# A change to a kernel

A Trainium2 kernel in Tile. Each change is traced through the code before it is run; then its result is given, and at the end why.

## The inputs

From the reference program:

~~~python
D_MODEL = 1024
BATCH = 1
SEQ = 256
DEPTH = 1
GRID_W = 64
CTX_LEN = 256
GLA_HEADS = 4
GLA_DK = 64
GLA_DV = 128
GLA_WIDTH = GLA_HEADS * GLA_DV
GATE_RANK = 16
GATE_NORMALIZER = 16.0
CHUNK = 64
POOL_WINDOWS = (2, 4, 8, 16)
POOL_GROUP = 128
POOL_WIDTH = POOL_GROUP * len(POOL_WINDOWS)
MIX_WIDTH = GLA_WIDTH + POOL_WIDTH
Q_COLS = GLA_HEADS * GLA_DK
K_COLS = GLA_HEADS * GLA_DK
V_COLS = GLA_WIDTH
G_COLS = GLA_WIDTH
A_COLS = 2 * GATE_RANK
P_COLS = POOL_WIDTH
OFF_K = Q_COLS
OFF_V = OFF_K + K_COLS
OFF_G = OFF_V + V_COLS
OFF_A = OFF_G + G_COLS
OFF_P = OFF_A + A_COLS
IN_COLS = OFF_P + P_COLS
N_GROUPS = 4
EXPERTS_PER_GROUP = 8
N_EXPERTS = N_GROUPS * EXPERTS_PER_GROUP
TOP_K_INNER = 2
D_EXPERT = 256
EPS = 1e-6
Q_BLOCK = 128
ROPE_THETA = 10000.0
GN_EPS = 1e-5
NEG_BIG = -1e30
A_HEADS = 8
A_HEAD_DIM = 64
IDX_HEADS = 8
IDX_DIM = 64
TOPK_MAX = 256
A_WIDTH = A_HEADS * A_HEAD_DIM
R_HEADS = 4
R_QK_DIM = 128
R_V_DIM = 256
R_WIDTH = R_HEADS * R_V_DIM
D_FF = 2816
def setup_inputs(seed=0):
    out = dict(first_inputs(seed))
    for name, value in second_inputs(seed + 1).items():
        if name != "x":
            out[name + "_2"] = value
    return out
def setup_inputs(seed=0):
    import zlib
    import numpy as np
    out = dict(_drawn_inputs(seed))
    spreads = {}
    factors = {'gla_norm_g': 2.784,
     'pool_scale': 3.337,
     'ffn1_norm_2': 4.737,
     'mix_norm_2': 2.789,
     'ret_gn_2': 6.997,
     'ffn2_norm_2': 5.49,
     'ple_norm_2': 8.0}
    for name, (base, spread) in spreads.items():
        noise = np.random.default_rng([zlib.crc32(name.encode()), seed]).standard_normal(out[name].shape)
        drawn = base * np.exp(spread * noise) if base else spread * noise
        out[name] = __import__('jax').numpy.asarray(drawn.astype(out[name].dtype))
    for name, factor in factors.items():
        out[name] = (out[name] * factor).astype(out[name].dtype)
    return out
~~~

## The kernel

This version passes the check below. Parts that the changes do not touch are left out, as marked.

~~~python
from contextlib import ExitStack, contextmanager
import numpy as np
import concourse.bass as bass
import concourse.tile as tile
from concourse import mybir
from concourse._compat import with_exitstack
F32 = mybir.dt.float32
F32R = mybir.dt.float32r
I32 = mybir.dt.int32
BF16 = mybir.dt.bfloat16
AF = mybir.ActivationFunctionType
ALU = mybir.AluOpType
AX = mybir.AxisListType
PSUM = bass.MemoryType.PSUM
P = 128
D = 1024
KD = 8
NE = 32
NU = 11
CAP = 32
NEG = -1e30
GONE = -3e38
TWO_PI_A = 6.28125
TWO_PI_B = float(np.float32(2 * np.pi - 6.28125))
TWO_PI_C = float(2 * np.pi - 6.28125 - float(np.float32(2 * np.pi - 6.28125)))
PI_SAFE = 3.1415925
def shape_constants():
    k = np.arange(P)[:, None]
    m = np.arange(P)[None, :]
    same = (k // 64) == (m // 64)
    blocks = [
# ... lines 32 to 34 left out
        np.concatenate([k // 64 == m[:, 0:32], k // 64 == m[:, 0:32] - 2, np.tile(np.arange(1, 33)[None, :], (P, 1)),
# ... lines 36 to 44 left out
    def window(n, w):
        lo = w // 2
        hi = w - 1 - lo
        i = np.arange(n)
        a, b = np.clip(i - lo, 0, n), np.clip(i + hi + 1, 0, n)
        mat = (i[None, :] >= a[:, None]) & (i[None, :] < b[:, None])
        return mat / (b - a)[:, None]
# ... lines 52 to 71 left out
def body(ctx: ExitStack, tc: tile.TileContext, I, out, dbg=None):
    nc = tc.nc
    mm = nc.tensor.matmul
    V, S, G = nc.vector, nc.scalar, nc.gpsimd
    cp = ctx.enter_context(tc.tile_pool(name="cp", bufs=1))
    xp = ctx.enter_context(tc.tile_pool(name="xp", bufs=1))
    gp4 = ctx.enter_context(tc.tile_pool(name="gp4", bufs=11))
    gp2 = ctx.enter_context(tc.tile_pool(name="gp2", bufs=7))
    gp1 = ctx.enter_context(tc.tile_pool(name="gp1", bufs=6))
    sp = ctx.enter_context(tc.tile_pool(name="sp", bufs=2))
    psa = ctx.enter_context(tc.tile_pool(name="psa", bufs=4, space=PSUM))
    psb = ctx.enter_context(tc.tile_pool(name="psb", bufs=4, space=PSUM))
    ends = {"left": ctx.enter_context(ExitStack()), "right": ctx.enter_context(ExitStack())}
    kinds, turn_of = {}, {}
    SHAPES = {"g4": ([P, 1024], F32), "raw": ([P, 2048], F32), "hi": ([P, 1024], F32R), "lo": ([P, 1024], F32R), "mw": ([P, 3, 512], F32)}
    def weight_pools(side, *pools):
        ends[side].close()
        for kind in SHAPES:
            kinds[kind] = [x for x in kinds.get(kind, []) if x[0] != side]
            turn_of[kind] = 0
        for kind, bufs in pools:
            name = f"{kind}{side[0]}{sum(x[0] == side for x in kinds[kind])}"
            pool = ends[side].enter_context(tc.tile_pool(name=name, bufs=bufs, side=side, reuse_waits="tile"))
            kinds[kind] += [(side, pool)] * bufs
    def weight(kind, name=None, dt=None):
        of = kinds[kind]
        pool = of[turn_of[kind] % len(of)][1]
        turn_of[kind] += 1
        shape, dt0 = SHAPES[kind]
        return pool.tile(shape, dt or dt0, tag=kind, name=name or kind)
    def t4x(name, dt=F32):
        return weight("g4", name, dt)
    weight_pools("left", ("raw", 3), ("hi", 4), ("lo", 4), ("g4", 3))
    weight_pools("right", ("raw", 2), ("hi", 2), ("lo", 2))
    def acc():
        return psa.tile([P, 512], F32, tag="acc", name="acc")
    def bank():
        return psb.tile([P, 512], F32, tag="mm", name="mm")
    def small(n, name, bufs=2, dt=F32):
        return sp.tile([P, n], dt, tag=name, name=name, bufs=bufs)
    def t4(name, dt=F32):
        return gp4.tile([P, 1024], dt, tag="g4", name=name)
    def t2(name, dt=F32):
        return gp2.tile([P, 512], dt, tag="g2", name=name)
    def t1(name, dt=F32):
        return gp1.tile([P, 256], dt, tag="g1", name=name)
    def blocks(name, n, dt=F32, x=0):
        tiles = [(t4x if i < x else t4)(f"{name}{i}", dt).rearrange("p (a b) -> p a b", b=256) for i in range((n + 3) // 4)]
        return [tiles[k // 4][:, k % 4, :] for k in range(n)], tiles
    def blocks2(name, n, x=0):
        tiles = [(t4x if i < x else t4)(f"{name}{i}", F32R).rearrange("p (a i b) -> p a i b", a=2, i=2) for i in range(n // 2)]
        return [tiles[k // 2][:, k % 2] for k in range(n)]
    def show(name, ap):
        if dbg is not None and name in dbg:
            nc.sync.dma_start(dbg[name], ap)
    def v2(ap):
        return ap.rearrange("p (a b) -> p a b", a=2)
    def v4(ap):
        return ap.rearrange("p (a b) -> p a b", a=4)
    def load(src, a, b):
        t = weight("raw")
        v = t[:, : a * b].rearrange("p (a b) -> p a b", a=a)
        nc.sync.dma_start(v, src)
        return v
    behind = []
    @contextmanager
    def after(instructions):
        with ExitStack() as order:
            for i in instructions:
                order.enter_context(tc.issue_after(i.ins))
            yield
    def split(raw):
        a, b = raw.shape[1], raw.shape[2]
        hi = weight("hi")
        lo = weight("lo")
        h = hi[:, : a * b].rearrange("p (a b) -> p a b", a=a)
        l = lo[:, : a * b].rearrange("p (a b) -> p a b", a=a)
        with after(behind):
            split_act(h, l, raw)
        return h, l
    def kxn(w, k0, nk, c0, n):
        return load(w[k0 * P:(k0 + nk) * P, c0:c0 + n].rearrange("(k p) f -> p k f", p=P), nk, n)
    def split_act(hi, lo, src):
        S.copy(hi, src)
        return V.tensor_tensor(lo, src, hi.bitcast(F32), op=ALU.subtract)
    newton = []
    def rsqrt(ss, n, scale, eps, name, ss2=None):
        v, z, t = (small(n, name + x, 4) for x in "vzt")
        f1 = -float(np.cbrt(2.0 * scale ** 0.5))
        f0 = -((-f1 * 8.0 / 3.0) ** 0.2)
        if ss2 is not None:
            if eps:
                V.tensor_scalar(v, ss, ss2, eps / scale, op0=ALU.add, op1=ALU.add)
            else:
                V.tensor_tensor(v, ss, ss2, op=ALU.add)
        elif eps:
            V.tensor_scalar(v, ss, eps / scale, None, op0=ALU.add)
        else:
            v = ss
        bits = 0x5F3759DF - float(np.log2(-f0)) * 2.0 ** 23 - 2.0 ** 31
        V.tensor_scalar(z.bitcast(I32), v.bitcast(I32), -0.5, bits, op0=ALU.mult, op1=ALU.add)
        for f in (f0, f1):
            if n == 1:
                V.tensor_scalar(t, z, v, z, op0=ALU.mult, op1=ALU.mult)
            else:
                V.tensor_tensor(t, z, v, op=ALU.mult)
                V.tensor_tensor(t, t, z, op=ALU.mult)
            if f == f0:
                V.scalar_tensor_tensor(t, t, 10.0 / 3.0 / (f * f), t, op0=ALU.subtract, op1=ALU.mult)
                V.scalar_tensor_tensor(z, t, 5.0 / f ** 4, z, op0=ALU.add, op1=ALU.mult)
            else:
                newton[:] = [V.scalar_tensor_tensor(z, t, 3.0 / (f * f), z, op0=ALU.subtract, op1=ALU.mult)]
        return z
    def rms(xt):
        ss = small(2, "rmsss", 4)
        junk = gp2.tile([P, 1024], BF16, tag="g2", name="junk")
        for i in range(2):
            c = slice(i * 512, (i + 1) * 512)
            S.activation(junk[:, c], xt[:, c], AF.Square, accum_out=ss[:, i:i + 1])
        return rsqrt(ss[:, 0:1], 1, 1.0 / D, 1e-6, "rms", ss[:, 1:2])
    def row_bcast(dst, row, n):
        nc.sync.dma_start(dst, bass.AP(tensor=row.tensor, offset=row.offset, ap=[[0, P], [1, n]]))
        return dst
    cst = cp.tile([P, 4, P], F32, name="cst")
# ... lines 196 to 198 left out
    LF, LB, SF, SB, AFW = (tri[:, i * P:(i + 1) * P] for i in range(5))
# ... lines 200 to 207 left out
    xres = xp.tile([P, 2, D], F32, name="xres")
    xT2 = xp.tile([P, KD, 2, 256], F32R, name="xT2")
    xTh, xTl = xT2[:, :, 0, :], xT2[:, :, 1, :]
    cstr = cp.tile([P, 3, P], F32R, name="cstr")
    identr, onesr, strictr = (cstr[:, i, :] for i in range(3))
    CI = cp.tile([P, 2, 32], F32R, name="CI")
    vT = cp.tile([P, 44], F32, name="vT")
    sT = cp.tile([P, KD, 32], F32, name="sT")
# ... lines 216 to 239 left out
    def tok_panel(lhs, w, c0, n, skip=(0, 0), between=None):
        pa = [(acc(), acc()) for _ in lhs]
        for kh in range(2):
            tok_mm(pa, lhs, w, c0, n, 0, KD - 1, kh, skip)
            if between:
                between()
        return pa
    def col_block(raw, x2, nk):
        hi, lo = split(raw)
        pb = bank()
        for k in range(nk):
            mm(pb, hi[:, k, :], x2[k], start=k == 0, stop=False, skip_group_check=True)
        for k in range(nk):
            mm(pb[:, 0:256], lo[:, k, :], x2[k][:, 0:256], start=False, stop=k == nk - 1, skip_group_check=True)
        return pb
    def halves(dst, pb):
        S.copy(dst, pb[:, 256:512])
        V.tensor_tensor(dst, dst, pb[:, 0:256], op=ALU.add)
    def down(w, nk, hh, hl, order=None, between=None):
        pa = [[acc() for _ in range(2)] for _ in range(2)]
        order = order or list(range(0, nk, 2))
        seq = [k + kk for k in order for kk in range(2)]
        def step(k, t, hi, lo, ns=(0, 1)):
            c = slice(t * P, (t + 1) * P)
            for n in ns:
                mm(pa[t][n], hh[k][:, c], hi[:, 0, n * 512:(n + 1) * 512], start=k == seq[0], stop=False)
            for n in ns:
                mm(pa[t][n], hl[k][:, c], hi[:, 0, n * 512:(n + 1) * 512], start=False, stop=False)
            for n in ns:
                mm(pa[t][n], hh[k][:, c], lo[:, 0, n * 512:(n + 1) * 512], start=False, stop=k == seq[-1])
        late = []
        for k0 in order:
            if between and k0 == order[len(order) // 2]:
                between()
            raw = kxn(w, k0, 2, 0, D)
            for kk in range(2):
                parts = split(raw[:, kk:kk + 1, :])
                step(k0 + kk, 0, *parts)
                if k0 + kk in seq[-4:]:
                    late.append((k0 + kk, parts))
                else:
                    step(k0 + kk, 1, *parts)
        for n in range(2):
            for k, parts in late:
                step(k, 1, *parts, ns=(n,))
        return pa
    def ffn_pair(wg, wu, c0, hh, hl, k0):
        rg, ru = kxn(wg, 0, 8, c0[0], 256), kxn(wu, 0, 8, c0[1], 256)
        for m in range(2):
            sg, su = t1("ffsg"), t1("ffsu")
            for dst, raw in ((sg, rg), (su, ru)):
                halves(dst, col_block(raw[:, :, m * P:(m + 1) * P], xT2_, KD))
            S.activation(sg, sg, AF.Silu)
            V.tensor_tensor(sg, sg, su, op=ALU.mult)
            split_act(hh[k0 + m], hl[k0 + m], sg)
# ... lines 295 to 298 left out
    def ada_load(k, c0, nk, n):
        return kxn(I["w_ada"][0], k, nk, c0, n)
# ... lines 301 to 306 left out
    def ada_row(pa, w, k, nch):
        for j in range(nch):
            mm(pa[32 * j:32 * j + 32, :], sT[:, k, :], w[:, 512 * j:512 * j + 512], start=k == 0, stop=False)
    def ada_end(pa, j0, nch):
        for j in range(nch):
            sel = ident[:12, j0 + j:j0 + j + 1].to_broadcast([12, 32])
            mm(pa[32 * j:32 * j + 32, :], sel, b12, start=False, stop=True)
        row = t2("modrow")
        S.copy(row[:32 * nch, :], pa[:32 * nch, :])
        return row
    def ada_wide(j):
        part = t4x("ada")
        G.memset(part, 0.0)
        nc.sync.dma_start(part[0:1, :], I["b_ada"][0:1, j * D:(j + 1) * D])
        return part
    def ada_step(part, j, k2):
        w = load(I["w_ada"][0, 2 * k2 * P:(2 * k2 + 2) * P, j * D:(j + 1) * D].rearrange("(k p) f -> p k f", p=P), 2, D)
        for kk in range(2):
            V.scalar_tensor_tensor(part, w[:, kk, :], sT[:, 2 * k2 + kk, 0:1], part, op0=ALU.mult, op1=ALU.add)
    def spread(part, add=None, mul=None):
        for n in range(2):
            c = slice(n * 512, (n + 1) * 512)
            pb = bank()
            mm(pb, ones, part[:, c], start=True, stop=True)
            if mul is None:
                S.copy(part[:, c], pb)
            else:
                V.scalar_tensor_tensor(part[:, c], pb, add, mul[:, c], op0=ALU.add, op1=ALU.mult)
    wa = t1("wa").rearrange("p (k f) -> p k f", f=32)
    wd = t2("wd")[:65, :]
    V.memset(wd, 0.0)
    def norm_T(src, name):
        xn = [t4("xn"), t4("xn")]
        dst, tiles = blocks(name, KD)
        rr = [rms(src[t]) for t in range(2)]
# ... lines 342 to 370 left out
    modT = cp.tile([P, 4, 4, 2], F32, name="modT")
    V.tensor_copy(modT, pt.rearrange("p (s j c) -> p j s c", s=4, c=32)[:, :, :, 0:2])
    modT = modT.rearrange("p j s v -> p (j s) v")
    gaT = cp.tile([P, KD, 2], F32, name="gaT")
# ... lines 375 to 378 left out
    for src, tiles, v, hs, ls in ((cT, cTt, 1, cTht, cTlt),
                                  (xT, xTt, 0, [xTh[:, 0:4, :], xTh[:, 4:8, :]], [xTl[:, 0:4, :], xTl[:, 4:8, :]])):
# ... lines 381 to 390 left out
    def gate_load():
        return [kxn(I["w_ada"][0], 4 * (k2 % 2) + 2 * (k2 // 2), 2, 5 * D, D) for k2 in range(4)]
    grow = cp.tile([P, 512], F32, name="grow")
# ... lines 394 to 434 left out
        V.tensor_tensor(la[i], la[i], lt[i], op=ALU.subtract)
# ... lines 436 to 441 left out
    def sums(o, terms):
        n = 2 * len(terms)
        for i, (mask, x, c) in enumerate((m, x, c) for m, both, c in terms for x in both):
            mm(o, mask, x[:, c], start=i == 0, stop=i == n - 1)
# ... lines 446 to 448 left out
    def ada_some(n=None):
        for _ in range(next(ada_share) if n is None else n):
            if steps:
                j, k2 = steps.pop(0)
                if k2 == 0:
                    wide[j] = ada_wide(j)
                ada_step(wide[j], j, k2)
# ... lines 456 to 470 left out
    F_, B_ = slice(0, 256), slice(256, 512)
# ... lines 472 to 493 left out
    dec = cp.tile([P, 2, 2, 4], F32, name="dec")
# ... lines 495 to 502 left out
    for t in range(2):
        pb = bank()
        pc = bank()
        for d, (inc, rest) in enumerate(((LF, SF), (LB, SB))):
            c = slice(256 * d, 256 * d + 256)
            sums(pb[:, c], [(inc, lax[t], c)])
            sums(pc[:, c], [(rest, lax[t], c)])
        S.activation(eb[:, t], v2(pb), AF.Exp, scale=1.0 / 16.0)
        S.activation(enb[:, t], v2(pb), AF.Exp, scale=-1.0 / 16.0)
        S.activation(est[:, t], v2(pc), AF.Exp, scale=1.0 / 16.0)
    for t in range(2):
        qb_ = qk[:, t, None, 0:256].to_broadcast([P, 2, 256])
# ... lines 515 to 519 left out
    kbT = v4(t4("kbT"))
    for src, dst in ((eb, qbT), (enb, kbT)):
        for t in range(2):
            pb = bank()
            for u in range(4):
                nc.tensor.transpose(pb[:, u * P:(u + 1) * P], src[:, t, u // 2, (u % 2) * P:(u % 2) * P + P], ident)
            S.copy(dst[:, :, t * P:(t + 1) * P], v4(pb))
    gate_moe(gate_load())
# ... lines 528 to 540 left out
    for t in range(2):
        for d, mask in ((0, LF), (1, LB)):
            w = sc[t][d] = v4(t2("sc"))
            G.memset(w, 0.0)
            pe, po = bank(), bank()
            for h in range(4):
                r = slice((h % 2) * 64, (h % 2) * 64 + 64)
                o = (pe, po)[h % 2][:, (h // 2) * P:(h // 2 + 1) * P]
                mm(o, kbT[r, 2 * d + h // 2, t * P:(t + 1) * P], qbT[r, 2 * d + h // 2, t * P:(t + 1) * P],
                   start=True, stop=True)
            w4 = w.rearrange("p (a b) c -> p a b c", b=2)
            for b, pb in ((0, pe), (1, po)):
                V.copy_predicated(w4[:, :, b, :], mask[:, None, :].to_broadcast([P, 2, P]).bitcast(I32),
                                  v2(pb[:, 0:256]))
        V.tensor_tensor(sc[t][0], sc[t][0], sc[t][1], op=ALU.add)
    catT, catt = blocks("catT", KD)
    cah, caht = blocks("cah", KD, F32R)
    cal, calt = blocks("cal", KD, F32R)
    pp = tok_panel((xL,), w_in, 1568, 512, (0, 0), ada_some)
    p_ = v2(t4("p_"))
# ... lines 561 to 563 left out
    wp = v4(t2("wp"))
    nc.sync.dma_start(wp, I["w_pool"][0].rearrange("g c d -> c g d"))
    mT = v4(t4("mT"))
    for g2 in range(2):
# ... lines 568 to 574 left out
    for g in range(4):
        pb = bank()
        mm(pb[:, :256], wp[:, g, :], mT[:, g, :], start=True, stop=True)
        S.activation(catT[4 + g], pb[:, :256], AF.Copy, scale=pscT[:, g:g + 1])
    split_act(caht[1], calt[1], catt[1])
    ada_some(16)
    gta, shm, gm = wide[2], wide[3], wide[4]
    experts = [list(range(3 * u, min(3 * u + 3, NE))) for u in range(NU)]
    wi, wo = {}, {}
    def unit_load(src, e):
        t = weight("mw")
        nc.sync.dma_start(t[:, :len(e)], src.rearrange("e p f -> p e f"))
        return t
    def unit_loads(u, some=12):
        e = experts[u]
        a, b = e[0], e[-1] + 1
        for k in range(KD):
            if k < some and (u, k) not in wi:
                wi[u, k] = unit_load(I["w_expert_in"][0, a:b, k * P:(k + 1) * P, :], e)
        for n in range(2):
            for k in range(2):
                if 8 + 2 * n + k < some and (u, k, n) not in wo:
                    wo[u, k, n] = unit_load(I["w_expert_out"][0, a:b, k * P:(k + 1) * P, n * 512:(n + 1) * 512], e)
    wr = t2("wr")[:, :KD * 40].rearrange("p (k f) -> p k f", k=KD)
    G.memset(wr, 0.0)
    nc.sync.dma_start(wr[:, :, 0:4], I["w_router_group"][0].rearrange("(k p) f -> p k f", p=P))
    nc.sync.dma_start(wr[:, :, 8:40], I["w_router_expert"][0].rearrange("(k p) f -> p k f", p=P))
    shT, gmT, base = small(8, "shT", 1), small(8, "gmT", 1), small(40, "base", 1)
    def columns():
        pb = bank()
        for i, part in enumerate((shm, gm)):
            for n in range(2):
                j = 32 * (2 * i + n)
                mm(pb[j:j + 32, :], ones[:, 0:32], part[:, n * 512:(n + 1) * 512], start=True, stop=True)
        row = t2("modrow")
        S.copy(row, pb)
        pb = bank()
        for k in range(4):
            nc.tensor.transpose(pb[:, k * P:(k + 1) * P], row[:, k * P:(k + 1) * P], ident)
        cols = pb.rearrange("p (k j c) -> p c j k", j=4, c=32)
        V.tensor_copy(shT.rearrange("p (j k) -> p j k", j=2), cols[:, 0, 0:2])
        V.scalar_tensor_tensor(gmT.rearrange("p (j k) -> p j k", j=2), cols[:, 0, 2:4], 1.0,
                               g2T.rearrange("p (j k) -> p j k", j=2), op0=ALU.add, op1=ALU.mult)
        pb = bank()
        for k in range(2):
            for j in range(4):
                mm(pb[32 * j:32 * j + 32, 0:40], shT[:, 2 * j + k:2 * j + k + 1].to_broadcast([P, 32]), wr[:, 2 * j + k, :],
                   start=k == 0, stop=k == 1)
        row = small(40, "brow", 1)
        V.tensor_scalar(row, pb[:, 0:40], 1.0 / 32.0, None, op0=ALU.mult)
        mm(pb[:, 64:104], ones, row, start=True, stop=True)
        V.tensor_copy(base, pb[:, 64:104])
        V.memset(base[:, 4:8], GONE)
        V.tensor_tensor(wr, wr, gmT[:, :, None].to_broadcast([P, KD, 40]), op=ALU.mult)
        spread(gta)
    pe, po = bank(), bank()
    oo, orr = [], []
    for t in range(2):
        ss = small(4, "oss")
        junk = t1("ojunk")[:, :P]
        for h in range(4):
            c0 = 256 * t + (h // 2) * P
            o = (pe, po)[h % 2][:, c0:c0 + P]
            r = slice((h % 2) * 64, (h % 2) * 64 + 64)
            mm(o, sc[t][0][:, h, :], v_[:, t, h * P:(h + 1) * P], start=True, stop=False, skip_group_check=True)
            for d in range(2):
                for cc in range(2):
                    n = 2 * t + cc
                    mm(o[cc * 64:cc * 64 + 64, :], qbT[r, 2 * d + h // 2, n * 64:(n + 1) * 64],
                       stt[d][r, n, h // 2, :], start=False, stop=d == 1, skip_group_check=True)
            S.activation(junk, o, AF.Square, accum_out=ss[:, h:h + 1])
            oo.append(o)
        orr.append(rsqrt(ss, 4, 1.0 / P, 1e-6, "orm"))
    weight_pools("right", ("mw", 5))
    pg = tok_panel((xL,), w_in, 1024, 512, (0, 0), ada_some)
    unit_loads(0, 5)
    sg = v2(t4("sg"))
    glg = t1("glg")[:, :P]
    row_bcast(glg, I["gla_norm_g"][0], P)
    for t in range(2):
        S.activation(sg[:, t, :], pg[0][t], AF.Silu)
        V.tensor_tensor(v4(sg[:, t, :]), v4(sg[:, t, :]), glg[:, None, :].to_broadcast([P, 4, P]), op=ALU.mult)
        o_sb = v4(t2("osb"))
        pt = bank()
        for h in range(4):
            V.scalar_tensor_tensor(o_sb[:, h, :], oo[4 * t + h], orr[t][:, h:h + 1], sg[:, t, h * P:(h + 1) * P],
                                   op0=ALU.mult, op1=ALU.mult)
            nc.tensor.transpose(pt[:, h * P:(h + 1) * P], o_sb[:, h, :], ident)
        S.copy(catt[0][:, :, t * P:(t + 1) * P], v4(pt))
    split_act(caht[0], calt[0], catt[0])
    show("cat0", catt[0])
    show("cat1", catt[1])
    po = down(I["w_out"][0], KD, cah, cal, (4, 6, 0, 2), columns)
    lg40 = small(80, "lg", 1).rearrange("p (t f) -> p t f", t=2)
    lg4, lg = lg40[:, :, 0:8], lg40[:, :, 8:40]
    xr = xT2.rearrange("p k i c -> p (k i c)").rearrange("p (i t d) -> p i t d", i=2, t=2)
    xrh, xrl = xr[:, 0], xr[:, 1]
    rr, rr_last, x1T = [], [], []
    def x1_tile(t):
        om = t4("om")
        x1T.append(t4("x1T").rearrange("p (k c) -> p k c", c=P))
        pbs = [bank(), bank()]
        for n in range(2):
            c = slice(n * 512, (n + 1) * 512)
            V.tensor_tensor(om[:, c], po[t][n], gta[:, c], op=ALU.mult)
            V.tensor_tensor(xres[:, t, c], xres[:, t, c], om[:, c], op=ALU.add)
            for kk in range(4):
                k = 4 * n + kk
                nc.tensor.transpose(pbs[n][:, kk * P:(kk + 1) * P], xres[:, t, k * P:(k + 1) * P], ident)
            S.copy(x1T[t][:, 4 * n:4 * n + 4, :], v4(pbs[n]))
        rr.append(rms(xres[:, t, :]))
        rr_last.append(newton[-1])
    def logits(t):
        pl = bank()
        for k in range(KD):
            mm(pl[:, 0:40], x1T[t][:, k, :], wr[:, k, :], start=k == 0, stop=k == KD - 1)
        V.scalar_tensor_tensor(lg40[:, t, :], pl[:, 0:40], rr[t], base, op0=ALU.mult, op1=ALU.add)
    gtm = t4("gtm")
    with tc.high_priority():
        x1_tile(0)
        logits(0)
    x1_tile(1)
    logits(1)
    def gate_spread(row):
        for n in range(2):
            pb = bank()
            mm(pb, gsel[:, n:n + 1].to_broadcast([P, P]), row, start=True, stop=True)
            S.copy(gtm[:, n * 512:(n + 1) * 512], pb)
    gate_spread(grow)
    show("x1", xres)
    def gather_parts(t):
        S.activation(xrh[:, t, :], xres[:, t, :], AF.Copy, scale=rr[t])
        V.scalar_tensor_tensor(xrl[:, t, :], xres[:, t, :], rr[t], xrh[:, t, :].bitcast(F32), op0=ALU.mult,
                               op1=ALU.subtract)
    weight_pools("left", ("mw", 4), ("mw", 5), ("mw", 2))
    turn_of["mw"] = len(wi)
    for u in range(2):
        unit_loads(u)
    places, xgs = {}, {}
    def place(b):
        us = slice(2 * b, min(2 * b + 2, NU))
        nu = us.stop - us.start
        n = 4 * nu
        p4 = t2("p4", F32R).rearrange("p (t e s) -> p t e s", t=2, s=32)[:, :, 0:n]
        s4 = slot4.rearrange("p t u i -> p t (u i)")[:, :, 8 * b:8 * b + n]
        for t in ((0, 1) if b == 0 else (slice(0, 2),)):
            shape = [P, n, 32] if b == 0 else [P, 2, n, 32]
            V.tensor_tensor(p4[:, t], (iota[:, None, :] if b == 0 else iota[:, None, None, :]).to_broadcast(shape),
                            s4[:, t, :, None].to_broadcast(shape), op=ALU.is_equal)
        places[b] = p4.rearrange("p t e s -> p t (e s)")
        xgs[b] = []
    def tops(src, n, name, then, dt=F32):
        w = src.shape[2]
        m8 = small(16, name + "m").rearrange("p (t n) -> p t n", t=2)
        wn = small(2 * w, name + "w", 1).rearrange("p (t n) -> p t n", t=2)
        k8 = small(16, name + "k").rearrange("p (t n) -> p t n", t=2)
        to = small(2 * w, name + "o", 1, dt).rearrange("p (t n) -> p t n", t=2)
        V.memset(k8, -GONE)
        for t in range(2):
            V.max(m8[:, t, :], src[:, t, :])
        V.tensor_copy(k8[:, :, 0:n], m8[:, :, 0:n])
        for t in range(2):
            V.match_replace(wn[:, t, :], k8[:, t, :], src[:, t, :], 2 * -GONE / 3)
        V.tensor_scalar(to, wn, 0.6 * -GONE, then[1], op0=then[0], op1=ALU.mult)
        return to, m8
# ... lines 740 to 750 left out
    many = small(33, "many", 1)
    V.memset(many, 0.0)
    slot = small(66, "slot", 1).rearrange("p (t f) -> p t f", t=2)
# ... lines 754 to 771 left out
    V.tensor_scalar(slot4[:, :, :, 0], slot4[:, :, :, 0], -float(CAP), None, op0=ALU.add)
    placed = V.tensor_scalar(slot4[:, :, NU - 1, 3], slot4[:, :, NU - 1, 3], -float(CAP), None, op0=ALU.add)
    place(0)
    which = small(11, "which", 1)
    V.scalar_tensor_tensor(which, own[:, :, 2], 2.0, own[:, :, 1], op0=ALU.mult, op1=ALU.add)
    V.tensor_tensor(which, which, pow4, op=ALU.mult)
    ownsum = small(1, "ownsum")
    V.tensor_reduce(ownsum, which, axis=AX.X, op=ALU.add)
    owners = small(1, "owners", 1, I32)
    V.tensor_copy(owners, ownsum)
    e4 = small(8, "e4").rearrange("p (t n) -> p t n", t=2)
    V.tensor_tensor(e4, lg4[:, :, 0:4], gm8[:, :, 0:1].to_broadcast([P, 2, 4]), op=ALU.subtract)
    S.activation(e4, e4, AF.Exp)
    gp = small(2, "gp")
    V.tensor_reduce(gp, e4, axis=AX.X, op=ALU.add)
    gate3 = cp.tile([P, 2, 33], F32, name="gate3")
    V.memset(gate3, 0.0)
    gates = gate3[:, :, 0:32]
    V.tensor_tensor(gates, lg, em8[:, :, 0:1].to_broadcast([P, 2, 32]), op=ALU.subtract)
    S.activation(gates, gates, AF.Exp)
    ws = small(2, "ws")
    V.tensor_tensor(gates, gates, dispf, op=ALU.mult)
    V.tensor_reduce(ws, gates, axis=AX.X, op=ALU.add)
    V.tensor_tensor(ws, ws, gp, op=ALU.mult)
# ... lines 796 to 798 left out
    V.tensor_scalar(limit, own.rearrange("p u i -> p (u i)"), float(CAP), float(CAP), op0=ALU.mult, op1=ALU.add)
    V.tensor_tensor(many, many, limit, op=ALU.subtract)
    V.tensor_scalar(many, many, 0.0, None, op0=ALU.max)
    loads = small(32, "loads", 1, I32)
# ... lines 803 to 817 left out
    split_act(g3[:, :, :, 0], g3[:, :, :, 1], gate4.rearrange("p t u i -> p t (u i)"))
    def beyond():
        over = nc.values_load(mosti[0:1, 0:1], min_val=0, max_val=256)
        with tc.If(over > 0):
            go = small(64, "go", 1).rearrange("p (t f) -> p t f", t=2)
            V.tensor_tensor(go, slot[:, :, 0:32], limit[:, None, 0:32].to_broadcast([P, 2, 32]), op=ALU.is_gt)
            V.tensor_tensor(go, go, gates, op=ALU.mult)
            h2T, _ = blocks("h2T", KD)
            for k in range(KD):
                pb = bank()
                for t in range(2):
                    for i, src in enumerate((xrh, xrl)):
                        mm(pb[:, t * P:(t + 1) * P], src[:, t, k * P:(k + 1) * P], identr, start=i == 0, stop=i == 1)
                S.activation(h2T[k], pb[:, 0:256], AF.Identity, bias=shT[:, k:k + 1], scale=gmT[:, k:k + 1])
            with tc.For_i(0, NE, 1) as e:
                excess = nc.values_load(loads[0:1, bass.ds(e, 1)], min_val=0, max_val=256)
                with tc.If(excess > 0):
                    e_in, e_out = I["w_expert_in"][0, bass.ds(e, 1)][0], I["w_expert_out"][0, bass.ds(e, 1)][0]
                    pair_ = [bank(), bank()]
                    for c in range(2):
                        for m in range(2):
                            part = t4("part").rearrange("p (k f) -> p k f", k=KD)
                            c0 = 256 * c + P * m
                            nc.sync.dma_start(part, e_in[:, c0:c0 + P].rearrange("(k p) f -> p k f", p=P))
                            for k in range(KD):
                                mm(pair_[m][:, c * 256:(c + 1) * 256], part[:, k, :], h2T[k],
                                   start=k == 0, stop=k == KD - 1)
                    ho = v2(t2("ho"))
                    for m in range(2):
                        S.activation(ho[:, m, :], pair_[m][:, 0:256], AF.Silu)
                        V.tensor_tensor(ho[:, m, :], ho[:, m, :], pair_[m][:, 256:512], op=ALU.mult)
                    parts = [t4("part"), t4("part")]
                    for k in range(2):
                        nc.sync.dma_start(parts[k], e_out[k * P:(k + 1) * P, :])
                    for t in range(2):
                        for n in range(2):
                            pa = bank()
                            c = slice(n * 512, (n + 1) * 512)
                            for k in range(2):
                                mm(pa, ho[:, k, t * P:(t + 1) * P], parts[k][:, c], start=k == 0, stop=k == 1)
                            yo = t2("yo")
                            V.scalar_tensor_tensor(yo, pa, go[:, t, bass.ds(e, 1)], gtm[:, c], op0=ALU.mult, op1=ALU.mult)
                            V.tensor_tensor(xres[:, t, c], xres[:, t, c], yo, op=ALU.add)
    y = [(acc(), acc()), (acc(), acc())]
    def gather_mm(b, k2, pb, i, ts=(0, 1)):
        w = places[b].shape[2]
        for kk in range(2):
            k = 2 * k2 + kk
            for t in ts:
                mm(pb[:, kk * 256:kk * 256 + w], (xrh, xrl)[i][:, t, k * P:(k + 1) * P], places[b][:, t, :],
                   start=i == 0 and t == 0 and kk == 0, stop=i == 1 and t == 1, skip_group_check=True)
    def gather(b, k2, pb=None):
        if k2 % 2 == 0:
            xgs[b].append(v4(t4("xg")))
        g = xgs[b][-1][:, 2 * (k2 % 2):2 * (k2 % 2) + 2, :]
        if pb is None:
            pb = bank()
            gather_mm(b, k2, pb, 0)
        gather_mm(b, k2, pb, 1)
        w = places[b].shape[2]
        for kk in range(2):
            k = 2 * k2 + kk
            S.activation(g[:, kk, 0:w], pb[:, kk * 256:kk * 256 + w], AF.Identity, bias=shT[:, k:k + 1],
                         scale=gmT[:, k:k + 1])
    def way_back(q):
        pb = bank()
# ... lines 884 to 889 left out
        V.tensor_reduce(gs, g8, axis=AX.X, op=ALU.add)
# ... lines 891 to 895 left out
    def tiles_of(q, w):
        if q == NU - 1:
            return [w[:, 0], w[:, 0], w[:, 1], w[:, 1]]
        i = nc.s_assert_within((owner >> (2 * q)) & 3, 0, 2, skip_runtime_bounds_check_because=
                               "at most one of a unit's two bits is set: its second or its third expert is the owner")
        return [w[:, bass.ds(i, 1)]] + [w[:, i] for i in range(3)]
    def in_proj(st_, q, kh):
        if kh == 0:
            st_["hp"] = bank()
        for k2 in range(4):
            k = 4 * kh + k2
            for i, w in enumerate(tiles_of(q, wi[q, k])):
                c = 128 * (q % 2) + 32 * i
                mm(st_["hp"][32 * i:32 * i + 32, :], xgs[q // 2][k // 4][:, k % 4, c:c + 32], w,
                   start=k == 0, stop=k == KD - 1, skip_group_check=True)
    def act(st_):
        sg = t1("esg")
        S.activation(sg, st_["hp"][:, 0:256], AF.Silu)
        V.scalar_tensor_tensor(sg, sg, st_["gs"], st_["hp"][:, 256:512], op0=ALU.mult, op1=ALU.mult)
        st_["sg"] = sg
    def turn(st_):
        tp = bank()
        for k in range(2):
            nc.tensor.transpose(tp[:, k * P:(k + 1) * P], st_["sg"][:, k * P:(k + 1) * P], ident)
        st_["z"] = v2(t1("z"))
        V.tensor_copy(st_["z"], v2(tp[:, 0:256]))
    def out_proj(st_, q):
        oo = [bank(), bank()]
        for n in range(2):
            for k in range(2):
                for i, w in enumerate(tiles_of(q, wo[q, k, n])):
                    r = slice(32 * i, 32 * i + 32)
                    mm(oo[n][r, :], st_["z"][:, k, r], w, start=k == 0, stop=k == 1, skip_group_check=True)
        st_["oo"] = oo
    def scatter(st_, q):
        oh, ol = t4("oh", F32R), t4("ol", F32R)
        for n in range(2):
            c = slice(n * 512, (n + 1) * 512)
            og_ = t2("og")
            V.tensor_tensor(og_, st_["oo"][n], gtm[:, c], op=ALU.mult)
            last = split_act(oh[:, c], ol[:, c], og_)
        for t in range(2):
            bk = st_["back"][:, t * P:(t + 1) * P]
            for n in range(2):
                c = slice(n * 512, (n + 1) * 512)
                mm(y[t][n], bk, oh[:, c], start=q == 0, stop=False)
                mm(y[t][n], bk, ol[:, c], start=False, stop=q == NU - 1)
        return last
    NB = (NU + 1) // 2
    owner = nc.values_load(owners[0:1, 0:1], engines=[mybir.EngineType.PE], min_val=0, max_val=4 ** 11 - 1)
    for t in range(2):
        with after([placed]):
            gather_parts(t)
    pbs = [bank() for _ in range(4)]
    for t in range(2):
        for k2 in range(4):
            gather_mm(0, k2, pbs[k2], 0, (t,))
    for k2 in range(4):
        gather(0, k2, pbs[k2])
    prev = None
    for q in range(NU):
        cur = {}
        unit_loads(q)
        if q == 2:
            fng = row_bcast(t4("fng"), I["final_norm_g"], D)
        if q % 2 == 0 and q // 2 + 1 < NB:
            place(q // 2 + 1)
        with tc.manual_schedule(engines={mybir.EngineType.PE}):
            in_proj(cur, q, 0)
            if q > 1:
                cur["gs"], cur["back"] = way_back(q)
            in_proj(cur, q, 1)
            if not cur.get("gs"):
                cur["gs"], cur["back"] = way_back(q)
            act(cur)
        if q == 0:
            prev = cur
            continue
        if q == 1:
            beyond()
            with tc.manual_schedule(engines={mybir.EngineType.PE}):
                gather(1, 0)
                turn(prev)
                gather(1, 1)
                out_proj(prev, 0)
        with tc.manual_schedule(engines={mybir.EngineType.PE}):
            scatter(prev, q - 1)
            if q // 2 + 1 < NB:
                gather(q // 2 + 1, 2 * (q % 2))
            turn(cur)
            if q // 2 + 1 < NB:
                gather(q // 2 + 1, 2 * (q % 2) + 1)
            out_proj(cur, q)
        if q == 6:
            for t in range(2):
                rh, rl = t4("rh", F32R), t4("rl", F32R)
                split_act(rh, rl, xres[:, t, :])
                for n in range(2):
                    c = slice(n * 512, (n + 1) * 512)
                    mm(y[t][n], identr, rh[:, c], start=False, stop=False)
                    mm(y[t][n], identr, rl[:, c], start=False, stop=False)
        prev = cur
    scattered = scatter(prev, NU - 1)
    weight_pools("right")
    weight_pools("left", ("raw", 5), ("hi", 6), ("lo", 6), ("g4", 3))
    def gain(row):
        return row_bcast(t4("gain"), row, D)
    def scaled(t, r, g):
        xn = t4("xn")
        for n in range(2):
            c = slice(n * 512, (n + 1) * 512)
            last = V.scalar_tensor_tensor(xn[:, c], xres[:, t, c], r, g[:, c], op0=ALU.mult, op1=ALU.mult)
        return xn, last
    def scaled_T(t, r, g, xn=None):
        xn = xn or scaled(t, r, g)[0]
        for n in range(2):
            pb = bank()
            for kk in range(4):
                k = 4 * n + kk
                nc.tensor.transpose(pb[:, kk * P:(kk + 1) * P], xn[:, k * P:(k + 1) * P], ident)
            c = (slice(None), slice(4 * n, 4 * n + 4), slice(t * P, (t + 1) * P))
            last = split_act(xTh[c], xTl[c], v4(pb))
        return last
    def by_tile(norm, raws, n, each=None):
# ... lines 1020 to 1022 left out
        parts, outs = [[] for _ in raws], [[None, None] for _ in raws]
        ahead = 2 if norm is None or len(norm) == 3 else 0
        def rest(a=ahead, b=None):
            for i, r in pieces[a:b]:
                parts[i].append(split(r))
        for i, r in pieces[:ahead]:
            parts[i].append(split(r))
        for t in range(2):
# ... lines 1031 to 1033 left out
            elif t == 0:
                pre, scale, g = norm[:3]
                pre(0)
                behind[:] = [scaled_T(0, scale(0), g), pre(1)]
                r1 = scale(1)
                behind.extend(norm[3:] and norm[3])
                x1 = None
# ... lines 1041 to 1067 left out
    def residual_norm(pa, row):
        def pre(t):
            for n in range(2):
                c = slice(n * 512, (n + 1) * 512)
                last = V.scalar_tensor_tensor(xres[:, t, c], pa[t][n], 0.5, xres[:, t, c], op0=ALU.mult, op1=ALU.add)
            return last
        return pre, lambda t: rms(xres[:, t, :]), gain(row)
    def ffn(norm, wg, wu, wdn):
        hh, _ = blocks("hh", 22, F32R, 3)
# ... lines 1077 to 1079 left out
        def each(t, o, c):
            S.activation(sgs[t], o[0][:, 0:256], AF.Silu)
            V.tensor_tensor(sgs[t], sgs[t], o[1][:, 0:256], op=ALU.mult)
        def finish(t):
            pt = bank()
            for m in range(2):
                nc.tensor.transpose(pt[:, m * P:(m + 1) * P], sgs[t][:, m * P:(m + 1) * P], ident)
            for m in range(2):
                tk = slice(t * P, (t + 1) * P)
                split_act(hh[m][:, tk], hl[m][:, tk], pt[:, m * P:(m + 1) * P])
        by_tile(norm, raws, 256, each)
        finish(0)
        for j in range(1, 11):
            ffn_pair(wg, wu, (256 * j, 256 * j), hh, hl, 2 * j)
            if j == 1:
                finish(1)
        return down(wdn, 22, hh, hl)
    g_next = gain(I["ffn1_norm_2"][0])
    s1 = [small(2, "x2s1") for _ in range(2)]
    s2 = [small(2, "x2s2") for _ in range(2)]
    squares = []
    def in_turn(engine, f, *args, **kw):
        with after(turns.setdefault(engine, [])):
            turns[engine] = [f(*args, **kw)]
    turns = {"v": [scattered]}
    def pre_x2(t):
        if t:
            return turns["v"][0]
        junk = gp2.tile([P, 1024], BF16, tag="g2", name="junk")
        def square(src, dst):
            in_turn("s", S.activation, junk[:, 0:512], src, AF.Square, accum_out=dst)
        V.tensor_tensor(xres[:, 0, 0:512], y[0][0], fng[:, 0:512], op=ALU.mult)
        for t, n in ((1, 0), (0, 1), (1, 1)):
            c = slice(n * 512, (n + 1) * 512)
            in_turn("v", V.tensor_tensor, xres[:, t, c], y[t][n], fng[:, c], op=ALU.mult)
        for t in range(2):
            for n in range(2):
                c = slice(n * 512, (n + 1) * 512)
                square(y[t][n], s1[t][:, n:n + 1])
                square(xres[:, t, c], s2[t][:, n:n + 1])
        squares.extend(turns["s"])
        return turns["v"][0]
    def scale_x2(t):
        w = small(1, "x2w")
        V.tensor_scalar(w, s1[t][:, 0:1], s1[t][:, 1:2], 1e-6, op0=ALU.add, op1=ALU.mult)
        V.tensor_scalar(w, w, s2[t][:, 0:1], 1e-12 * D, op0=ALU.add, op1=ALU.add)
        return rsqrt(s2[t][:, 1:2], 1, 1.0 / D, 0.0, "rms", w)
    pa = ffn((pre_x2, scale_x2, g_next, squares), I["ffn1_w_gate_2"][0], I["ffn1_w_up_2"][0], I["ffn1_w_down_2"][0])
    for t in range(2):
        with after(behind):
            r1 = rsqrt(s1[t][:, 0:1], 1, 1.0 / D, 1e-6, "rx2", s1[t][:, 1:2])
            V.tensor_scalar(xres[:, t, :], xres[:, t, :], r1, None, op0=ALU.mult)
    show("x2", xres)
    norm = residual_norm(pa, I["mix_norm_2"][0])
    posi = cp.tile([P, 2], I32, name="posi")
    nc.sync.dma_start(posi, I["positions_2"][0].rearrange("(t p) -> p t", p=P))
    inv = cp.tile([P, 96], F32, name="inv")
    row_bcast(inv, I["invfreq"], 96)
    posf = cp.tile([P, 2], F32, name="posf")
# ... lines 1139 to 1141 left out
    sin = cp.tile([P, 2, 96], F32, name="sin")
    cos = cp.tile([P, 2, 96], F32, name="cos")
# ... lines 1144 to 1152 left out
    V.tensor_tensor(cos, ang, kr, op=ALU.add)
# ... lines 1154 to 1160 left out
    show("x3", xres)
    def rope(dst, src, t, heads, half):
        o = 0 if half == 32 else 32
        cb = cos[:, t, None, None, o:o + half].to_broadcast([P, heads, 2, half])
# ... lines 1165 to 1171 left out
        V.tensor_tensor(d4, s4, cb, op=ALU.mult)
# ... lines 1173 to 1176 left out
    def rope_T(dst, pa, heads, half):
        for t in range(2):
            raw, rot = t2("zq"), t2("zr")
            S.copy(raw, pa[t])
            rope(rot, raw, t, heads, half)
            pb = bank()
            for u in range(4):
                nc.tensor.transpose(pb[:, u * P:(u + 1) * P], rot[:, u * P:(u + 1) * P], ident)
            S.copy(dst[:, :, t * P:(t + 1) * P], v4(pb))
    iqT, aqT = v4(t4("iqT")), v4(t4("aqT"))
    ikT = cp.tile([P, 256], F32, name="ikT")
    akT = cp.tile([P, 256], F32, name="akT")
    av = cp.tile([P, 2, 64], F32, name="av")
    iw = cp.tile([P, 2, 8], F32, name="iw")
# ... lines 1191 to 1295 left out
    def retain_scores(h):
        rs = rss[h] = v2(t2("rs"))
        for jt in range(2):
            pb = bank()
            c = slice(jt * P, 256)
            mm(pb[:, c], rkT[:, h, jt * P:(jt + 1) * P], rqT[:, h, c], start=True, stop=True)
            V.tensor_tensor(rs[:, jt, c], pb[:, c], dmat[:, 4 * jt + h, c], op=ALU.mult)
# ... lines 1303 to 1318 left out
    def col_pair(w, c0, nk, x2):
        raw = kxn(w, 0, nk, c0, 256)
        cpr = v2(t2("cpr"))
        for m in range(2):
            halves(cpr[:, m, :], col_block(raw[:, :, m * P:(m + 1) * P], x2, nk))
        return cpr
    def pair(tiles, k2):
        return tiles[k2 // 2][:, 2 * (k2 % 2):2 * (k2 % 2) + 2, :]
# ... lines 1327 to 1330 left out
    for k2 in range(4):
# ... lines 1332 to 1345 left out
        for m in range(2):
            split_act(yr[2 * k2 + m][:, 0, :], yr[2 * k2 + m][:, 1, :], sgr[:, m, :])
    def half_tanh(dst, src):
        S.activation(dst, src, AF.Tanh, scale=0.5)
    sga, sgat = blocks("sga", KD)
# ... lines 1351 to 1365 left out
        V.tensor_tensor(g, g, a, op=ALU.add)
# ... lines 1367 to 1378 left out
    pre, scale, g_next = residual_norm(pa, I["ple_norm_2"][0])
# ... lines 1380 to 1392 left out
    junk = gp2.tile([P, 1024], BF16, tag="g2", name="junk")
    def gated(t, ps, a, b, i):
        c = slice(a, b)
        half_tanh(gt[t][:, c], ps)
        V.scalar_tensor_tensor(gt[t][:, c], gt[t][:, c], 1.0, prj[t][:, c], op0=ALU.add, op1=ALU.mult)
        last = V.tensor_tensor(xres[:, t, c], xres[:, t, c], gt[t][:, c], op=ALU.add)
        S.activation(junk[:, c], xres[:, t, c], AF.Square, accum_out=fss[:, t, i:i + 1])
        return last
# ... lines 1401 to 1424 left out
    def end(t, c):
        V.scalar_tensor_tensor(gt[t][:, c], xres[:, t, c], rs[t], fg[:, c], op0=ALU.mult, op1=ALU.mult)
        nc.sync.dma_start(out[0, t * P:(t + 1) * P, c], gt[t][:, c])
    by_tile(None, [[kxn(I["w_ple_gate_2"][0], 4 * kh, 4, 512, 512) for kh in range(2)]], 512, finish)
_INS = [
# ... lines 1430 to 1435 left out
def kernel(**inputs):
# ... lines 1437 to 1444 left out
    for name, a in named.items():
        arrays[f"in_{name}_dram"] = a
        aps[name] = nc.dram_tensor(f"in_{name}_dram", a.shape, _mybir.dt.from_np(a.dtype), kind="ExternalInput").ap()
    o = nc.dram_tensor("out_0_dram", (1, 256, 1024), _mybir.dt.float32, kind="ExternalOutput").ap()
# ... lines 1449 to 1453 left out
~~~

## The check

Each version is built for the chip and then run in the instruction-level simulator with its race detector on. The run must end, and the outputs must be finite and agree with the reference within bounds. A version can fail by a data race, a semaphore race, a deadlock, NaN or inf, wrong values, a read of memory that it has not written, or a refusal by the build. The simulator fills memory that was never written with NaN and refuses most reads of bytes that still belong to an earlier tile. Tile gives a tile its slot at its first write; tiles of one tag take their slots in the order in which the code first writes them, while other ready work may be reordered; a deadlock over slots is found when the kernel is built. The race detector takes semaphore waits and drains, with what follows from them, as order. Queue order serves between TensorE's matmuls and transposes, except in the row-tile case below; on another engine it does not order a compute instruction's write after an earlier compute instruction's read, whatever the distance. It also counts as data races, when nothing orders them, two engines on one PSUM bank and 32-partition quadrant, reads included; two matmuls from different row tiles of one tiling mode into one bank and quadrant; and two Pool instructions in which different Q7 cores both read or both write the same 16 partitions, the cores being counted from each operand's start partition. A wait on an engine's compute instruction covers its earlier compute instructions. Most reads of SBUF or PSUM bytes last written under another tensor's name are refused, padding included.

## Change 1, to the kernel above

~~~diff
--- before.py
+++ after.py
@@ -131,8 +131,9 @@
     def load(src, a, b):
         t = weight("raw")
         v = t[:, : a * b].rearrange("p (a b) -> p a b", a=a)
-        nc.sync.dma_start(v, src)
+        asked[:] = [nc.sync.dma_start(v, src)]
         return v
+    asked = []
     behind = []
     @contextmanager
     def after(instructions):
@@ -647,7 +648,10 @@
         orr.append(rsqrt(ss, 4, 1.0 / P, 1e-6, "orm"))
     weight_pools("right", ("mw", 5))
     pg = tok_panel((xL,), w_in, 1024, 512, (0, 0), ada_some)
-    unit_loads(0, 5)
+    def ahead():
+        columns()
+        with after(asked):
+            unit_loads(0, 5)
     sg = v2(t4("sg"))
     glg = t1("glg")[:, :P]
     row_bcast(glg, I["gla_norm_g"][0], P)
@@ -664,7 +668,7 @@
     split_act(caht[0], calt[0], catt[0])
     show("cat0", catt[0])
     show("cat1", catt[1])
-    po = down(I["w_out"][0], KD, cah, cal, (4, 6, 0, 2), columns)
+    po = down(I["w_out"][0], KD, cah, cal, (4, 6, 0, 2), ahead)
     lg40 = small(80, "lg", 1).rearrange("p (t f) -> p t f", t=2)
     lg4, lg = lg40[:, :, 0:8], lg40[:, :, 8:40]
     xr = xT2.rearrange("p k i c -> p (k i c)").rearrange("p (i t d) -> p i t d", i=2, t=2)
@@ -689,12 +693,17 @@
         for k in range(KD):
             mm(pl[:, 0:40], x1T[t][:, k, :], wr[:, k, :], start=k == 0, stop=k == KD - 1)
         V.scalar_tensor_tensor(lg40[:, t, :], pl[:, 0:40], rr[t], base, op0=ALU.mult, op1=ALU.add)
+    def gather_parts(t):
+        S.activation(xrh[:, t, :], xres[:, t, :], AF.Copy, scale=rr[t])
+        V.scalar_tensor_tensor(xrl[:, t, :], xres[:, t, :], rr[t], xrh[:, t, :].bitcast(F32), op0=ALU.mult,
+                               op1=ALU.subtract)
     gtm = t4("gtm")
     with tc.high_priority():
         x1_tile(0)
         logits(0)
     x1_tile(1)
     logits(1)
+    gather_parts(0)
     def gate_spread(row):
         for n in range(2):
             pb = bank()
@@ -702,10 +711,6 @@
             S.copy(gtm[:, n * 512:(n + 1) * 512], pb)
     gate_spread(grow)
     show("x1", xres)
-    def gather_parts(t):
-        S.activation(xrh[:, t, :], xres[:, t, :], AF.Copy, scale=rr[t])
-        V.scalar_tensor_tensor(xrl[:, t, :], xres[:, t, :], rr[t], xrh[:, t, :].bitcast(F32), op0=ALU.mult,
-                               op1=ALU.subtract)
     weight_pools("left", ("mw", 4), ("mw", 5), ("mw", 2))
     turn_of["mw"] = len(wi)
     for u in range(2):
@@ -942,21 +947,20 @@
                 mm(y[t][n], bk, ol[:, c], start=False, stop=q == NU - 1)
         return last
     NB = (NU + 1) // 2
-    owner = nc.values_load(owners[0:1, 0:1], engines=[mybir.EngineType.PE], min_val=0, max_val=4 ** 11 - 1)
-    for t in range(2):
-        with after([placed]):
-            gather_parts(t)
+    with after([placed]):
+        gather_parts(1)
     pbs = [bank() for _ in range(4)]
     for t in range(2):
         for k2 in range(4):
             gather_mm(0, k2, pbs[k2], 0, (t,))
     for k2 in range(4):
         gather(0, k2, pbs[k2])
+    owner = nc.values_load(owners[0:1, 0:1], engines=[mybir.EngineType.PE], min_val=0, max_val=4 ** 11 - 1)
     prev = None
     for q in range(NU):
         cur = {}
         unit_loads(q)
-        if q == 2:
+        if q == 8:
             fng = row_bcast(t4("fng"), I["final_norm_g"], D)
         if q % 2 == 0 and q // 2 + 1 < NB:
             place(q // 2 + 1)
@@ -971,8 +975,9 @@
         if q == 0:
             prev = cur
             continue
+        if q == 5:
+            beyond()
         if q == 1:
-            beyond()
             with tc.manual_schedule(engines={mybir.EngineType.PE}):
                 gather(1, 0)
                 turn(prev)
~~~

### Trace

1. The hunks in order.
- `load`: keeps the last raw-load DMA in a new list `asked`. Sync queue, tag `raw`.
- `unit_loads(0, 5)` leaves its place after `tok_panel` and goes into `ahead()`, behind `columns()` and under `after(asked)`. Tag `mw`, right pool of 5 slots.
- `down(...)` gets `ahead` as `between`.
- `gather_parts` is defined earlier, and `gather_parts(0)` is traced after `logits(1)` without `after([placed])`. It touches `xrh`, `xrl` (views of `xT2`), `xres`, `rr[0]`.
- The old definition is removed.
- `gather_parts(1)` keeps `after([placed])`. The `owner` load on PE moves behind the four gathers of block 0.
- The `fng` load moves from q == 2 to q == 8. Tag `g4`, pool `gp4`, 11 slots.
- `beyond()` moves from q == 1 to q == 5. It touches `xres`, `g4`, `g2`, and `psb` with 4 banks.

2. `asked`. The name is bound directly after `def load` and before any call, so the closure finds it. `after` reads `i.ins` of the value `dma_start` returns. The printed code so far passes only compute instructions to `after`; what `dma_start` returns is not printed. The edge is a same-engine order on the sync queue and carries no data.

3. `ahead` inside `down`. `order` is (4, 6, 0, 2), so `order[len(order) // 2]` is 0 and `between()` runs before the third `kxn`. `asked` then holds the load of `w_out` rows 768:1024 (k0 = 6), because the printed `columns()` contains no `load`. Can the five `mw` loads and that DMA wait on each other? The k0 = 6 load needs a left `raw` slot, and splits traced earlier free it. The five loads need five right slots. `weight_pools("right", ("mw", 5))` opened them, with `reuse_waits="tile"` on the old right tiles, whose users are all traced before that line. Every edge points backwards in the trace, so no cycle forms.

4. `mw` turns. `some=5` loads `wi[0, 0..4]` at turns 0 to 4; `8 + 2*n + k < 5` never holds, so no `wo` tile is loaded. `down` returns before `turn_of["mw"] = len(wi)`, which is therefore still 5. The left pools add 4 + 5 + 2 = 11 entries after the 5 right ones, and the next tile takes entry 5. The mapping is unchanged.

5. `gather_parts(0)` earlier. It reads `xres[:, 0, :]` and `rr[0]`, both written in `x1_tile(0)`. It overwrites half of `xT2`, whose printed readers (the `tok_panel` calls) were traced before `down`, so the write follows them as a tracked dependency on the same tile. `rr[0]` is tag `rmsz` with 4 slots, two of them live here. The scalar copy writes `xrh[:, 0]` and the vector line reads it through `.bitcast(F32)` under the same name. The removed `after([placed])` was an order for speed only: `placed` writes `slot4`, which `gather_parts` never touches. Lines 740 to 817 are partly left out; the printed ones do not use `xT2`.

6. `owner`. Its first use is `tiles_of(q, wi[q, k])` in `in_proj(cur, 0, 0)`, inside the loop. The load stands directly before `prev = None`, ahead of that use, and `owners` was written by `V.tensor_copy(owners, ownsum)` much earlier.

7. `fng` at q == 8. Its first reader is `pre_x2`, after the loop. The slot is held from q = 8 rather than q = 2, which lowers the `g4` demand in trips 2 to 7. At q = 8 the live `g4` tiles are `gtm`, `fng`, `xgs[4]` (2), `xgs[5]` (up to 2), `oh` and `ol`: 8 of 11.

8. `beyond()` at q == 5: the data it reads. `xrh` and `xrl` are complete since step 5 and are not rewritten until `scaled_T` after the loop. It adds into `xres`, and the residual is taken by `split_act(rh, rl, xres[:, t, :])` at q == 6. Since 5 < 6, the overflow terms still reach `y`. `gather_parts` reads `xres` before both the old and the new position, so `xr` never holds those terms in either version. The printed tiles `loads`, `slot`, `shT`, `gmT` and `gate3` each have a slot of their own. The definitions of `limit` and `mosti` are left out.

9. PSUM banks at the block. `psa` holds the four `y` accumulators, and `beyond` uses only `bank()`. At q == 1 the banks live on entry were `cur["hp"]` and the bank of `way_back`, both read in full by instructions traced before the block. At q == 5 there is more: `prev["oo"]` was written by `out_proj(cur, 4)` in trip 4 and is read by `scatter(prev, 4)`, which is traced after `beyond()`. Two of the four `psb` banks therefore stay held across the whole `If`, whose instructions run as one unit. Does the block fit in the other two?

10. Bank use inside the block. The `h2T` loop takes one `pb` per k, released after `S.activation(h2T[k], pb[:, 0:256], ...)`, so two free banks alternate for k = 0 to 7. In the expert loop `pair_ = [bank(), bank()]` takes both free banks. Their last readers are the `Silu` and `V.tensor_tensor(ho[:, m, :], ho[:, m, :], pair_[m][:, 256:512], ...)`. `pa` is first written by `mm(pa, ho[:, k, ...], parts[k][:, c], ...)`, which already depends on `ho`, so `pair_[0]` is releasable without any instruction that needs `pa`. The four `pa` tiles then rotate through the two banks, each freed by the line that writes `yo`. The peak need is 2 and the supply is 2. Slots come from a free pool at first write, and all `pb`, `pair_` and `pa` tiles are released by readers inside the block. The count closes with no margin. The gathers of trip 4 and `hp` of trip 5 are evacuated by scalar and vector lines that precede the block and need nothing from it.

11. SBUF slots at the block. Trip 4 ran `gather(3, 0)` and `gather(3, 1)`, so one tile of `xgs[3]` is live; `xgs[2]` was last read by `in_proj(cur, 5, 1)`. Held across: `gtm` and `xgs[3][0]`. Inside: 2 for `h2T`, and six `part` tiles that can rotate. Even all six at once gives 2 + 2 + 6 = 10 of 11. In `g2` (7 slots) `places[3]` is held, plus whatever `way_back` keeps for `prev` and `cur`; its lines are left out. Two such tiles leave 4 slots for `ho` and a rotating `yo`. In `g1` `esg` of unit 5 outlives the block, `z` of unit 4 having been read by `out_proj`.

12. Open accumulation in `y`. At q == 5 the groups started by `start=q == 0` are open. The Trainium skill, "PSUM — Partial Sum Buffer", states that a first matmul clears the written-bits only of the bank holding its output. The `start=True` matmuls of `beyond` go to `psb` banks, and two live tiles do not share a bank, so the bits of `y` stay set for `scatter(prev, 4)`. The data of `oo` is likewise untouched.

13. Weighing. No step found a fault that is certain. The riskiest new situation is the `If` block running with two `psb` banks held by `prev["oo"]`; it is closed by `pair_ = [bank(), bank()]` being the largest simultaneous need and by its readers preceding the first write of `pa`. A slot deadlock at build is the possible failure if the left-out `way_back` keeps a bank for longer, and a refusal over `.ins` of a DMA ranks below it. The forecast is that this version passes.

Verdict before the run: it passes the check (chance of passing: 70 in 100).

### Result

The version deadlocked.

~~~text
DeadlockException: Deadlock detected!
Tile mm_2495 (needed by I-2489, BassTileConditionalBlock from kernel.py::826) is waiting for a slot of tag 'mm' (without tag= or offset=, a tile's tag is its name) of pool 'psb' (bufs=4); only 2 of that tag's slots are held (by mm_2382, mm_2383), but this control-flow block can't start until as many are free as its body uses.
Tile mw_2871 (needed by I-2872, InstDMACopy from kernel.py::587) is waiting for a slot of tag 'mw' (without tag= or offset=, a tile's tag is its name) of pool 'mwr0' (bufs=5); all of that tag's slots are held by mw_2417, mw_2728, mw_2730, mw_2732, mw_2734.
Tile mw_2873 (needed by I-2874, InstDMACopy from kernel.py::587) is waiting for a slot of tag 'mw' (without tag= or offset=, a tile's tag is its name) of pool 'mwl0' (bufs=4); all of that tag's slots are held by mw_2419, mw_2421, mw_2423, mw_2712.
Tile mw_2881 (needed by I-2882, InstDMACopy from kernel.py::587) is waiting for a slot of tag 'mw' (without tag= or offset=, a tile's tag is its name) of pool 'mwl4' (bufs=5); all of that tag's slots are held by mw_2714, mw_2716, mw_2718, mw_2720, mw_2722.
Tile mw_2891 (needed by I-2892, InstDMACopy from kernel.py::587) is waiting for a slot of tag 'mw' (without tag= or offset=, a tile's tag is its name) of pool 'mwl9' (bufs=2); all of that tag's slots are held by mw_2724, mw_2726.
If the tiles on a line above must be live at the same time, raise bufs= for their tag or give some of them another tag.
  line 1454, in kernel: with _tile.TileContext(nc) as tc:
~~~

## Trying a fix

The first line of the message says that the conditional block I-2489 waits for `mm` slots of `psb`: two of four are held, by mm_2382 and mm_2383, and the block starts only when as many are free as its body uses. The holders match `prev["oo"]`, written by `out_proj(cur, 4)` and last read by `scatter(prev, 4)`, which is traced after `beyond()`. Its `og_` does not use `xres`, yet the block's tiles of the same tag stand first, so neither side moves. Step 10 let two banks rotate; the message shows that two free do not admit the body. The `mw` lines follow: later weight loads wait for readers behind the block. `if q == 5:` set this off, since at q == 1 no `oo` existed. A repair must place the block after `scatter(prev, q - 1)` and before the next banks.

~~~diff
--- before.py
+++ after.py
@@ -976,6 +976,4 @@
             prev = cur
             continue
-        if q == 5:
-            beyond()
         if q == 1:
             with tc.manual_schedule(engines={mybir.EngineType.PE}):
@@ -986,4 +984,7 @@
         with tc.manual_schedule(engines={mybir.EngineType.PE}):
             scatter(prev, q - 1)
+        if q == 5:
+            beyond()
+        with tc.manual_schedule(engines={mybir.EngineType.PE}):
             if q // 2 + 1 < NB:
                 gather(q // 2 + 1, 2 * (q % 2))
~~~

With `scatter(prev, 4)` in front, `oo` is released, and `hp` was read by `act(cur)`, so all four `psb` banks can be free. The eight `g4` tiles of the body fit beside `gtm` and one `xgs[3]` tile: 10 of 11. The overflow still precedes the residual at q == 6. New risks are the split manual schedule and `y` groups left open across the block; `way_back` is partly left out. These weigh less than the closed wait. Chance of passing: 82 in 100.

The patched version passed the check.

The run confirms that the order `scatter`, `beyond()`, `gather` builds and passes; the patched version was not run on a chip. The patch cures the fault for the check and keeps the block at q == 5. It gives up tracing `scatter(prev, 4)` behind the block and splits `manual_schedule` in each trip from q == 1. "`y` groups left open" is no new risk: step 12 had them open already. The words "A repair must place the block after `scatter(prev, q - 1)`" are too strong: the block also got its banks at its old place at q == 1, where no `oo` was held.

## Why change 1 failed

The rule is the message's, for a tag such as `mm` of which the body uses no tile that already holds a slot: a control-flow block starts only when as many slots of the tag are free as its body uses. The body calls `bank()` 8 + 2 + 4 = 14 times, and needs at most the pool's 4. `scatter(prev, 4)` cannot go first: tiles of one tag are first written in code order, so its `g4` tiles `oh` and `ol` wait behind the block's `h2T` and `part`, and its `g2` tile `og_` behind the block's `ho` and `yo`. That mm_2382 and mm_2383 are the two banks of `oo` is read from the code, as the message does not give their lines; the passing patch agrees with it. Before the change, `out_proj(prev, 0)` followed `beyond()`.

On a chip. The build stops while the instructions are being ordered, so no program exists and nothing reaches a chip.

The trace in hindsight. Step 9 found the place: "Two of the four `psb` banks therefore stay held across the whole `If`". Step 10 closed it wrongly: "The peak need is 2 and the supply is 2." It took it as enough that tiles inside a block take slots one by one at first write, as in straight code, although step 9 had just noted that the block runs as one unit. The peak of 2 is a correct count of live banks, but it is not the entry condition. A close "with no margin" on unconfirmed builder behaviour did not support 70. Step 11 leaned on the same assumption for `g2`, where it left 4 slots "for `ho` and a rotating `yo`" against 1 + 4 such tiles in the body; the message does not name that tag. Step 13 again named `oo` as the riskiest point, but tied a possible deadlock to `way_back`. Its `.ins` worry did not occur: the patched version keeps `asked`.

To carry over. Wherever a control-flow block is placed or moved, list the tiles of each tag its body uses that are written before the block and still read after it. For a tag of which the body uses no tile that already holds a slot, compare the slots left free at entry with the number the body uses of the tag (at most the tag's `bufs`), which its peak of live tiles can understate: here two free slots of four did not admit a body that calls `bank()` 14 times.
